# A change to a kernel

A Trainium2 kernel in raw Bass. Each change is traced through the code before it is run; then its result is given, and at the end why.

## The inputs

From the reference program:

~~~python
D_MODEL = 1024
BATCH = 1
SEQ = 1024
DEPTH = 2
N_A = DEPTH // 2
N_B = DEPTH - N_A
HEAD_DIM = 64
N_MAIN_HEADS = 12
D_MAIN = N_MAIN_HEADS * HEAD_DIM
N_MEM_HEADS = 4
D_MEMH = N_MEM_HEADS * HEAD_DIM
D_MIX = D_MAIN + D_MEMH
MEM_LEN = 256
D_DECAY_LORA = 64
D_AAA_LORA = 64
D_GATE_LORA = 160
D_SHIFT = 3 * D_MAIN + D_DECAY_LORA + D_AAA_LORA + D_GATE_LORA
D_IN_A = D_SHIFT + D_MEMH
D_IN_B = 2 * D_MAIN + D_MEMH
D_KV = 2 * D_MAIN + N_MAIN_HEADS
D_FF = 256 * (-(-8 * D_MODEL // (3 * 256)))
BLOCK_Q = 128
RMS_EPS = 1e-6
GN_EPS = 64e-5
ATTN_SCALE = HEAD_DIM ** -0.5
NEG_INF = -1e30
kernel_name = "rwkv7_fox_yoco_memory_hybrid"
_drawn_inputs = setup_inputs
def setup_inputs(seed: int = 0) -> dict:
    key = jax.random.key(seed)
    ks = iter(jax.random.split(key, 40))
    f32 = jnp.float32
    def nrm(shape, scale):
        return jax.random.normal(next(ks), shape, f32) * scale
    def gain(shape):
        return 1.0 + nrm(shape, 0.02)
    d = D_MODEL
    return {
        "x": nrm((BATCH, SEQ, d), 1.0),
        "mem": nrm((BATCH, MEM_LEN, d), 1.0),
        "mix_norm": gain((DEPTH, d)),
        "w_out": nrm((DEPTH, D_MIX, d), 0.5 * D_MIX ** -0.5),
        "mem_norm": gain((DEPTH, d)),
        "w_mem_kv": nrm((DEPTH, d, 2 * D_MEMH), d ** -0.5),
        "mem_q_gain": gain((DEPTH, HEAD_DIM)),
        "mem_k_gain": gain((DEPTH, HEAD_DIM)),
        "ffn_norm": gain((DEPTH, d)),
        "w_gate_up": nrm((DEPTH, d, 2 * D_FF), d ** -0.5),
        "w_down": nrm((DEPTH, D_FF, d), 0.5 * D_FF ** -0.5),
        "a_w_in": nrm((N_A, d, D_IN_A), d ** -0.5),
        "a_mu": jax.random.uniform(next(ks), (N_A, D_SHIFT), f32),
        "a_w0": nrm((N_A, D_MAIN), 0.5),
        "a_w_up": nrm((N_A, D_DECAY_LORA, D_MAIN), 0.1),
        "a_a0": nrm((N_A, D_MAIN), 0.5),
        "a_a_up": nrm((N_A, D_AAA_LORA, D_MAIN), 0.5 * D_AAA_LORA ** -0.5),
        "a_g_up": nrm((N_A, D_GATE_LORA, D_MAIN), D_GATE_LORA ** -0.5),
        "a_k_k": 0.85 + nrm((N_A, D_MAIN), 0.05),
        "a_k_a": 1.0 + nrm((N_A, D_MAIN), 0.05),
        "a_r_k": nrm((N_A, N_MAIN_HEADS, HEAD_DIM), 0.1),
        "a_lnx_g": gain((N_A, D_MAIN)),
        "a_lnx_b": nrm((N_A, D_MAIN), 0.02),
        "kv_norm": gain((d,)),
        "w_kv": nrm((d, D_KV), d ** -0.5),
        "b_f": 2.0 + nrm((N_MAIN_HEADS,), 0.5),
        "k_gain": gain((HEAD_DIM,)),
        "b_w_in": nrm((N_B, d, D_IN_B), d ** -0.5),
        "b_q_gain": gain((N_B, HEAD_DIM)),
    }
def setup_inputs(seed=0):
    import zlib
    import numpy as np
    out = dict(_drawn_inputs(seed))
    spreads = {}
    factors = {'mix_norm': 5.516,
     'mem_norm': 27.988,
     'mem_q_gain': 27.265,
     'mem_k_gain': 28.731,
     'ffn_norm': 20.93,
     'a_k_k': 64.0,
     'a_k_a': 3.89,
     'a_lnx_g': 64.0,
     'a_lnx_b': 64.0,
     'kv_norm': 50.464,
     'k_gain': 155.452,
     'b_q_gain': 51.049,
     'a_w0': 2.811,
     'a_w_up': 3.545,
     'b_f': 9.479}
    for name, (base, spread) in spreads.items():
        noise = np.random.default_rng([zlib.crc32(name.encode()), seed]).standard_normal(out[name].shape)
        drawn = base * np.exp(spread * noise) if base else spread * noise
        out[name] = __import__('jax').numpy.asarray(drawn.astype(out[name].dtype))
    for name, factor in factors.items():
        out[name] = (out[name] * factor).astype(out[name].dtype)
    return out
~~~

## The kernel

This version passes the check below. Parts that the changes do not touch are left out, as marked.

~~~python
from contextlib import ExitStack
from collections import namedtuple
import math
import numpy as np
import concourse.bass as bass
from concourse import mybir
ALU = mybir.AluOpType
ACT = mybir.ActivationFunctionType
F32 = mybir.dt.float32
F32R = mybir.dt.float32r
AX_X = mybir.AxisListType.X
P = 128
D = 1024
KT = D // P
T = 1024
TT = T // P
HALF = 512
M = 256
HD = 64
D_MAIN = 768
PAIRS = D_MAIN // P
MEM_PAIRS = 2
D_FF = 2816
# ... lines 24 to 26 left out
C = 64
# ... lines 28 to 30 left out
SCALE = HD ** -0.5
# ... lines 32 to 34 left out
PROJ_PAIRS = ([(("keys", c), ("vt", PAIRS + c)) for c in range(PAIRS)] + [(("head", 0), ("head", 1))]
              + [(("head", 2 + i), ("gate", PAIRS + i)) for i in range(2)] + [(("head", 12), ("head", 13))]
              + [(("head", 4 + i), ("gate", PAIRS + 2 + i)) for i in range(2)] + [(("gate", 10), ("gate", 11))])
# ... lines 38 to 40 left out
def shape_constants():
    i = np.arange(P)
    r, c = i[:, None], i[None, :]
    same = (r // C) == (c // C)
    same64 = np.arange(P)[:, None] % C
    col64 = np.arange(C)[None, :]
# ... lines 47 to 52 stand in the diff
        "upto": same64 <= col64,
        "pair0": (same64 == col64 + 1) & (same64 % 2 == 1),
    }
    for l in range(LEVELS + 1):
        b = 1 << l
        cols[f"join{l}"] = ((col64 // b) % 2 == 1) & ((same64 // b) == (col64 // b) - 1)
    out = {k: v.astype(np.float32) for k, v in cols.items()}
    out["future"] = np.where(c > r, np.float32(1e30), np.float32(0))
    out["heads"] = np.stack([(i < HD), (i >= HD)], 1).astype(np.float32)
    out["rms_eps"] = np.full((P, 1), RMS_EPS, np.float32)
    out["ones"] = np.ones((P, 1), np.float32)
    out["minus_half"] = np.full((P, 16), -0.5, np.float32)
    place, at = {}, 0
# ... lines 66 to 68 left out
    return np.concatenate(list(out.values()), 1), place
class Program:
# ... lines 71 to 74 left out
        self.ctx = ExitStack()
# ... lines 76 to 79 left out
    def phase_begins(self, name):
# ... lines 81 to 84 left out
        self.sums = self.sem("sums")
        self.root = self.sem("root")
# ... lines 87 to 108 left out
    def sb(self, ctx, name, shape, dt=F32, side="left"):
        return ctx.enter_context(self.nc.sbuf_tensor(name, shape, dt, side=side))
    def strip(self, w, row0, tiles, col0, cols=P):
        return (w[row0:row0 + tiles * P, col0:col0 + cols].rearrange("(k p) c -> p k c", p=P), tiles, cols)
    def list_units(self):
# ... lines 114 to 117 left out
        self.pairs = 0
# ... lines 119 to 146 left out
        for l in range(2):
# ... lines 148 to 158 left out
            for f in range(FT):
                gate, up = (self.strip(i["w_gate_up"][l], 0, KT, o + f * P) for o in (0, D_FF))
# ... lines 161 to 184 left out
    def load_strip(self, sp, s):
        src, tiles, cols, _ = self.strips[s]
        if s >= RAW:
            sp.wait_ge(self.w_lo, self.strips[s - RAW][3])
        sp.dma_start(self.raw[:, s % RAW, 0:tiles, 0:cols], src).then_inc(self.w_raw[s % RAW], 16)
# ... lines 190 to 199 left out
    def gain_half(self, act, s, half):
        _, tiles, cols, _ = self.strips[s]
# ... lines 202 to 209 left out
        for half in range(2):
# ... lines 211 to 266 left out
        bank = self.ps
        mm = None
        tiles = sum(unit.sizes)
# ... lines 270 to 297 left out
    def halves(self, hi, lo, width=T):
        n = min(width, HALF)
        return lambda which, k, part: (hi, lo)[which][:, k, part * n:(part + 1) * n]
    def product(self, pe, j, bank, block, start, stop):
        pe.wait_ge(self.w_lo, j + 1)
        r = j % RING
        for k in range(HK):
            for a, w in enumerate((self.whi, self.wlo)):
                for h in (self.bh, self.bl)[:2 - a]:
                    mm = self.nc.tensor.matmul(self.ps[:, bank, :], w[:, r, k, :], h[:, block, k, :],
                                               start=(start and k == 0 and a == 0 and h is self.bh),
                                               stop=(stop and k == HK - 1 and a == 1), skip_group_check=True)
        mm.then_inc(self.block_done, 1)
    def build(self):
        nc, ctx = self.nc, self.ctx
        with ctx:
            ins = self.ins
# ... lines 315 to 321 stand in the diff
            self.u_dram = dram("u_dram", (23, P, T))
            self.kv_dram = dram("kv_dram", (13, P, T))
            self.memk_dram = dram("memk_dram", (4, P, M))
            self.memv_dram = dram("memv_dram", (4, P, M))
            self.c_dram = dram("c_dram", (12, T))
            self.act_dram = dram("act_dram", (FT, P, T))
# ... lines 328 to 369 left out
    def const(self, name):
        a, b = self.place[name]
        return self.k[:, a:b]
    def mask_ht(self, name):
        return self.const(name).rearrange("p (a b c) -> p a b c", a=1, b=1).broadcast_to([P, 2, 2, C])
    def phase_load(self):
        nc, ins, ps = self.nc, self.ins, self.ps
        with ExitStack() as scope:
# ... lines 378 to 404 left out
            loads.append((at, 1, slice(0, 32), ins["a_mu"][0][20 * P:D_SHIFT].rearrange("(n p) -> n p", p=32)))
            mu_last = at
            at += 1
            for name, ap in (("mem_q_gain0", ins["mem_q_gain"][0]), ("mem_q_gain1", ins["mem_q_gain"][1]),
# ... lines 409 to 411 left out
                for h in range(2):
                    loads.append((at, 1, slice(h * HD, (h + 1) * HD), ap.rearrange("(n p) -> n p", p=HD)))
                at += 1
            self.place_params["b_f"] = at
            loads.append((at, 1, slice(0, 12), ins["b_f"].rearrange("(n p) -> n p", p=12)))
            at += 1
            rows = at
            assert rows <= P
            self.place_params["one_minus_mu"] = at
# ... lines 421 to 427 stand in the diff
            def _(sp):
                for t in range(TT):
# ... lines 430 to 435 left out
            def _(act):
                act.dma_start(self.k[:], ins["consts"]).then_inc(consts_in, 16)
                act.wait_ge(stage_zero, 1)
                for row, n, cols, src in loads[1::2]:
                    act.dma_start(stage[row:row + n, cols], src).then_inc(rows_in, 16)
# ... lines 441 to 463 left out
            def _(pe):
# ... lines 465 to 476 left out
                nc.tensor.transpose(ps[:, 4, 0:rows], stage[0:rows, :], self.const("ident")[0:rows, 0:rows]).then_inc(params_turned, 1)
            @block.gpsimd
            def _(pool):
                pool.wait_ge(stage_zero, 1)
                for row, n, cols, src in loads[0::2]:
                    pool.dma_start(stage[row:row + n, cols], src).then_inc(self.params_in, 16)
# ... lines 483 to 489 left out
    def norm_act(self, act, gain, sq):
        for k in range(KT):
            self.nc.scalar.activation(self.hh[:, k, :], self.X[:, k, :], ACT.Copy, scale=self.param(gain, k)).then_inc(self.h_hi, 1)
        for k in range(KT):
            if k >= 2:
                act.wait_ge(self.added, max(k - 2, 1))
            self.nc.scalar.activation(sq[:, k % 2, :], self.X[:, k, :], ACT.Square).then_inc(self.squared, 1)
        act.wait_ge(self.sums, 1)
        self.nc.scalar.activation(sq[:, 0, :], self.bank2(3), ACT.Sqrt, scale=1.0 / D, bias=self.const("rms_eps")).then_inc(self.root, 1)
    def norm_dve(self, dve, gain, sq, rms):
        nc, ps = self.nc, self.ps
# ... lines 501 to 504 left out
        for k in range(1, KT):
# ... lines 506 to 508 left out
            nc.vector.tensor_tensor(rms[:], sq[:, 0, :] if k == 1 else rms[:], sq[:, k % 2, :], ALU.add).then_inc(self.added, 1)
        dve.wait_ge(self.root, 1)
        nc.vector.reciprocal(rms[:], sq[:, 0, :]).then_inc(self.rms_out, 1)
        dve.wait_ge(self.rms_out, 1)
    def norm_before(self, pe, i, rms):
        def before(k):
            if i == 0:
                pe.wait_ge(self.h_lo, k + 1)
            elif k == 0:
# ... lines 518 to 521 left out
                mm.then_inc(self.sums, 1)
        return before if i in (0, 2) else None
# ... lines 524 to 541 left out
    def norm_work(self, ctx, name, rms=None):
        return dict(sq=self.sb(ctx, f"sq_{name}", [P, 2, T]),
                    rms=rms or self.sb(ctx, f"rms_{name}", [P, T]), scaled=self.sb(ctx, f"scaled_{name}", [P, 2, T]),
                    evac=self.sb(ctx, f"evac_{name}", [P, 3, T]))
    def norm_and_gemm(self, block, name, plan, work, gain):
        nc, ps = self.nc, self.ps
        sq, rms, scaled, evac = (work[n] for n in ("sq", "rms", "scaled", "evac"))
# ... lines 549 to 559 left out
        ahead, sums_least, runs_set = sem("ahead"), sem("sums_least"), sem("runs_set")
# ... lines 561 to 566 left out
        head_sq, head_sums, head_root, head_rn, head_out = (sem("head_" + m) for m in ("sq", "sums", "root", "rn", "out"))
        gate_in, soft = sem("gate_in"), sem("soft")
        mem_sq, mem_sums, mem_ms, mem_rn, mem_bc, mem_hi, mem_lo, mem_out = (
            sem("mem_" + m) for m in ("sq", "sums", "ms", "rn", "bc", "hi", "lo", "out"))
        kinds = [kind for kind, _ in plan]
        before = lambda i, kind: kinds[:i].count(kind)
# ... lines 573 to 576 left out
        def head_gain(i):
            kind, c = plan[i]
            if kind == "keys":
                return self.param("k_gain")
            if kind == "memk":
                return self.param(f"mem_k_gain{c[0]}")
            if has_mem:
                return self.param("mem_q_gain0")
            return self.param("b_q_gain" if c < PAIRS else "mem_q_gain1")
# ... lines 586 to 613 left out
        def first_products(pe, i, k):
            mmul = nc.tensor.matmul
            if (i, k) == (n - 3, 0):
                pe.wait_ge(head_root, len(heads))
# ... lines 618 to 622 left out
            elif (i, k) == (n - 3, 3):
                pe.wait_ge(sums_least, 1)
                pe.wait_ge(f["lora_ready"], 1)
                pe.wait_ge(ahead, 3 * 16)
                for j in range(2):
                    mmul(ps[:, 6 + j, :], self.X[0:HD, 6, 0:P], lora[0:HD, at_half(j)], start=True, stop=True).then_inc(f["z_mm"], 1)
            elif (i, k) in ((n - 3, 6), (n - 2, 4)):
# ... lines 630 to 632 left out
                for j in range(2):
                    if not p:
                        pe.wait_ge(f["z_act"], j + 1)
                    mmul(ps[:, 6 + j, :], self.X[HD:P, 6, p * P:(p + 1) * P], lora[HD:P, at_half(j)], start=True, stop=True).then_inc(f["a_mm"], 1)
# ... lines 637 to 646 left out
            elif (i, k) == (n - 1, 0):
                pe.wait_ge(f["rk_done"], 1)
                for j in range(2):
                    pe.wait_ge(f["a_act"], j + 3)
                    mmul(ps[:, 6 + j, :], self.const("pairsum"), tmp[:, at_half(j)], start=True, stop=True).then_inc(f["rk_sum"], 1)
        def first_activations(act, i):
            activate = nc.scalar.activation
            if i == n - 5:
                landed(act, 18)
                activate(lora[0:HD, :], lora[0:HD, :], ACT.Tanh).then_inc(f["lora_ready"], 1)
# ... lines 657 to 659 left out
                act.wait_ge(ahead, 3 * 16)
                activate(tmp, rates[:, 1, :], ACT.Square, scale=self.param("a_k_k", 1)).then_inc(f["kk_sq"], 1)
            elif i == n - 4:
                for j in range(2):
                    act.wait_ge(f["z_mm"], j + 1)
                    activate(cum[:, at_half(j)], ps[:, 6 + j, :], ACT.Sigmoid, bias=self.param("a_w0", 0)).then_inc(f["z_act"], 1)
                act.wait_ge(mem_lo, 2)
                for j in range(2):
                    act.wait_ge(f["a_mm"], j + 1)
                    activate(a0[:, at_half(j)], ps[:, 6 + j, :], ACT.Sigmoid, bias=self.param("a_a0", 0)).then_inc(f["a_act"], 1)
            elif i == n - 3:
# ... lines 671 to 677 left out
                activate(tmp, a0, ACT.Identity, scale=self.param("a_k_a", 0), bias=self.param("one_minus_k_a", 0)).then_inc(f["rate_done"], 1)
                activate(self.X[:, 6, D_MAIN:D_MAIN + 16], chunks(dec)[:, :, C - 1], ACT.Copy).then_inc(f["decay_kept"], 1)
                for j in range(2):
                    act.wait_ge(f["a_mm"], j + 3)
                    activate(rates[:, 1, at_half(j)], ps[:, 6 + j, :], ACT.Sigmoid, bias=self.param("a_a0", 1)).then_inc(f["a_act"], 1)
# ... lines 683 to 719 left out
        def _(sp):
# ... lines 721 to 723 left out
            for i in range(n + 2):
# ... lines 725 to 731 left out
                if kinds[i] in ("vt", "gate"):
                    sp.wait_ge(act_formed, before(i, kinds[i]) + 1)
                elif kinds[i] == "shift":
                    sp.wait_ge(formed, before(i, "shift") + 1)
                elif i in heads:
                    sp.wait_ge(head_out, heads.index(i) + 1)
# ... lines 738 to 741 left out
                if has_mem and i == n - 6:
                    for row, weights in ((0, "a_w_up"), (HD, "a_a_up")):
                        sp.dma_start(self.X[row:row + HD, 6, 0:D_MAIN], self.ins[weights][0]).then_inc(ahead, 16)
                    landed(sp, 7)
                    sp.wait_ge(mem_lo, 2)
                    sp.dma_start(self.rates[:, 1, :], self.u_dram[7]).then_inc(ahead, 16)
                dst, src = target(i)
                sp.dma_start(dst, src).then_inc(stored[i % 3], 16)
            if has_mem:
                sp.wait_ge(ahead, 3 * 16)
# ... lines 752 to 756 left out
        def _(pool):
            for j in range(split_from, split_to):
                if has_mem and j == self.first_block(s0 + MEM_SUM + 5):
                    pool.wait_ge(mem_ms, 1)
                    nc.gpsimd.tensor_tensor(self.mem_small[:, 2, :], self.mem_small[:, 1, :], self.const("minus_half")[:, 0:2], ALU.pow).then_inc(mem_rn, 1)
                self.split_block(pool, j)
            if has_mem:
                pool.wait_ge(sums_least, 1)
                for p in range(2):
                    nc.gpsimd.tensor_tensor(small[:, 32 + 16 * p:48 + 16 * p], small[:, 16 * p:16 * p + 16], self.const("minus_half"), ALU.pow).then_inc(f["kk_rn"], 1)
        @block.scalar
        def _(act):
            link = self.linker(act, soft)
            self.norm_act(act, gain, sq)
            for i, (kind, c) in enumerate(plan[:taken]):
                if i in mem_prep:
                    l = mem_prep[i]
                    if l == 0:
                        act.wait_ge(self.rms_out, 1)
                        for b in range(2):
                            nc.scalar.activation(sq[:, b, :], self.mem_t[:, 4 * b:4 * b + 4, :].rearrange("p k m -> p (k m)"), ACT.Square).then_inc(mem_sq, 1)
# ... lines 778 to 791 left out
                if i in heads:
# ... lines 793 to 798 left out
                    if j >= 2:
                        act.wait_ge(head_out, j - 1)
                    nc.scalar.activation(sq[:, j % 2, 0:w], evac[:, i % 3, 0:w], ACT.Square).then_inc(head_sq, 1)
                for v in turned_after(i):
                    act.wait_ge(v_turned, before(v, "vt") + 1)
# ... lines 804 to 806 left out
                if i in heads:
                    act.wait_ge(head_sums, j + 1)
                    nc.scalar.activation(sq[:, j % 2, 0:w], self.bank2(3)[:, 0:w], ACT.Sqrt, scale=1.0 / HD,
                                         bias=self.const("rms_eps")).then_inc(head_root, 1)
                if kind == "f":
# ... lines 812 to 814 left out
                    nc.scalar.activation(sq[0:12, 0, :], sq[0:12, 0, :], ACT.Ln, bias=1.0).then_inc(soft, 1)
# ... lines 816 to 818 left out
        def _(dve):
# ... lines 820 to 823 left out
            for i, (kind, c) in enumerate(plan[:taken]):
# ... lines 825 to 843 left out
                if kind == "shift":
# ... lines 845 to 849 left out
                    nc.vector.scalar_tensor_tensor(
                        out=out[:, 1:T], in0=scaled[:, j % 2, 0:T - 1], scalar=mu, in1=out[:, 1:T], op0=ALU.mult, op1=ALU.add).then_inc(formed, 1)
# ... lines 852 to 863 left out
                elif kind == "f":
                    nc.vector.tensor_tensor(sq[0:12, 1, :], u[0:12, :], rms[0:12, :], ALU.mult).then_inc(gate_in, 1)
                    dve.wait_ge(gate_in, 1)
                    nc.vector.tensor_scalar(sq[0:12, 1, :], sq[0:12, 1, :], self.param("b_f")[0:12, :], None, ALU.add).then_inc(gate_in, 1)
# ... lines 868 to 875 left out
                if i in heads:
                    j, w = heads.index(i), M if kind == "memk" else T
                    dve.wait_ge(head_root, j + 1)
                    nc.vector.reciprocal(sq[:, j % 2, 0:w], sq[:, j % 2, 0:w]).then_inc(head_rn, 1)
                    dve.wait_ge(head_rn, j + 1)
                    nc.vector.scalar_tensor_tensor(out=out[:, 0:w], in0=out[:, 0:w], scalar=head_gain(i), in1=sq[:, j % 2, 0:w],
                                                   op0=ALU.mult, op1=ALU.mult).then_inc(head_out, 1)
# ... lines 883 to 885 left out
        def _(pe):
            def head_sum(i):
                j, w = heads.index(i), M if kinds[i] == "memk" else T
                pe.wait_ge(head_sq, j + 1)
                pe.wait_ge(head_root, j)
                if turned_before(i + 1):
                    pe.wait_ge(act_formed, turned_before(i + 1))
                for at in range(0, w, HALF):
                    mm = nc.tensor.matmul(ps[:, 6 + at // HALF, 0:min(HALF, w)], self.const("pairsum"), sq[:, j % 2, at:min(at + HALF, w)], start=True, stop=True)
                mm.then_inc(head_sums, 1)
            def before_k(i):
                norm = self.norm_before(pe, i, rms)
                def before(k):
# ... lines 899 to 905 left out
            for i, (kind, c) in enumerate(plan):
# ... lines 907 to 915 left out
                for v in turned_after(i):
# ... lines 917 to 919 left out
                    pe.wait_ge(head_root, sum(1 for h in heads if h + 1 <= i))
# ... lines 921 to 931 left out
                if i == MEM_SPREAD:
                    pe.wait_ge(mem_rn, 1)
                    for t in range(2):
                        mm = nc.tensor.matmul(ps[:, 6, t * P:(t + 1) * P], self.mem_small[:, 2, t:t + 1].broadcast_to([P, P]),
                                              self.const("ident"), start=True, stop=True)
# ... lines 937 to 940 left out
    def phase_project(self):
        nc, ps, X, st, bh, bl, tokens = self.nc, self.ps, self.X, self.st, self.bh, self.bl, self.tokens
        u0, end = self.first["proj"], self.first["out1"]
        N = len(PROJ_PAIRS)
# ... lines 945 to 947 left out
        H1, H2 = slice(0, HALF), slice(HALF, T)
        T2, T1, T3, T4 = X[:, HK:KT, H2], X[:, 0:HK, H2], X[:, 0:HK, H1], X[:, HK:KT, H1]
# ... lines 950 to 955 stand in the diff
        two = lambda x: x.rearrange("p (a c) -> p a c", a=2)
        first = lambda p: self.first_block(u0 + p)
        pairs = [None] + PROJ_PAIRS
        pair_holds = lambda p, kind, c: (kind, c) in pairs[p]
        heads = [(p, i) for p in range(1, N + 1) for i in range(2) if pairs[p][i][0] in ("keys", "head")]
        heads_of = lambda p: [j for j, (q, _) in enumerate(heads) if q == p]
        values = [p for p in range(1, N + 1) if pairs[p][1][0] == "vt"]
        gates = [(p, i) for p in range(1, N + 1) for i in range(2) if pairs[p][i][0] == "gate"]
        scalings = [(p, i) for p in range(1, N + 1) for i in range(2)]
        scale_no = lambda p, i: scalings.index((p, i)) + 1
        head_gain = lambda kind, c: self.param("k_gain" if kind == "keys" else "b_q_gain" if c < PAIRS else "mem_q_gain1")
        with ExitStack() as ctx:
            self.phase_begins("proj")
            sg = self.sem
            t_formed, t_hi, t_lo = sg("t_formed"), sg("t_hi"), sg("t_lo")
# ... lines 971 to 977 stand in the diff
            block = ctx.enter_context(nc.Block())
            @block.sync
            def _(sp):
                def store(p, i):
                    kind, c = pairs[p][i]
                    if kind in ("keys", "head"):
                        sp.wait_ge(head_out, heads.index((p, i)) + 1)
                    elif kind == "vt":
                        sp.wait_ge(v_out, values.index(p) + 1)
# ... lines 987 to 990 left out
                def first_operands():
                    sp.wait_ge(f_stored, 16)
                    wanted = [max(p for p in range(1, N + 1) if pair_holds(p, kind, c)) for kind, c in
                              (("keys", 0), ("vt", PAIRS), ("head", 0), ("gate", PAIRS))]
# ... lines 995 to 1029 left out
            def _(act):
# ... lines 1031 to 1037 left out
                def square_head(j):
                    p, i = heads[j]
                    act.wait_ge(scaled, scale_no(p, i))
                    if j >= 2:
                        act.wait_ge(head_out, j - 1)
# ... lines 1043 to 1049 stand in the diff
                def snap(p, i, part, bank):
                    copy(out(p, i)[:, part, :], ps[:, bank, :]).then_inc(snapped, 1)
                copy(bh[:, 1:6:4, HK - 1, :], two(X[:, KT - 1, :])).then_inc(self.h_hi, 1)
# ... lines 1053 to 1056 left out
                act.wait_ge(self.sums, 1)
                nc.scalar.activation(tokens[:, 0, :], ps[:, 6, 0:TT], ACT.Sqrt, scale=1.0 / D, bias=self.const("rms_eps")).then_inc(self.root, 1)
# ... lines 1059 to 1063 left out
                self.cast_block(act, first(1) + 6)
                act.wait_ge(rms_spread, 1)
                act.wait_ge(t_lo, 4)
# ... lines 1067 to 1073 stand in the diff
                            self.cast_block(act, j + 7 + i)
                    def gain_part(i):
                        if p + 2 <= N:
                            self.gain_half(act, self.units[u0 + p + 2].strips[i // 2], i % 2)
                    act.wait_ge(self.block_done, j + 1)
                    if p <= 2:
                        act.wait_ge(t_lo, 2)
                    else:
# ... lines 1082 to 1092 stand in the diff
                    ahead(2)
                    gain_part(1)
                    act.wait_ge(self.block_done, j + 4)
                    if p <= 2:
                        act.wait_ge(t_lo, 1)
                    else:
                        act.wait_ge(stored[p % 2][1], 16 * ((p - 1) // 2))
# ... lines 1100 to 1113 stand in the diff
                        act.wait_ge(f_in, 2)
                        nc.scalar.activation(f_soft, two(f_log), ACT.Abs).then_inc(f_part, 1)
                        act.wait_ge(f_part, 1)
                        nc.scalar.activation(f_soft, f_soft, ACT.Exp, scale=-1.0).then_inc(f_part, 1)
                    if p == 2:
                        act.wait_ge(f_part, 2)
                        nc.scalar.activation(f_soft, f_soft, ACT.Ln, bias=1.0).then_inc(f_part, 1)
                    if own:
                        square_head(own[0])
                    if p == N:
                        open_gate(N, 0)
                    act.wait_ge(self.block_done, j + 7)
                    snap(p, 1, 0, b)
                    ahead(6)
                open_gate(N, 1)
            @block.vector
            def _(dve):
                tt = nc.vector.tensor_tensor
                def sum_rest(n):
                    dve.wait_ge(t_hi, (2, 1, 3, 4)[n])
                    b, x = sums_of[n]
                    tt(bl[:, b, :, :], x, bh[:, b, :, :].bitcast(F32), ALU.subtract).then_inc(t_lo, 1)
# ... lines 1136 to 1141 left out
                def scale(p, i):
                    if i == 0:
                        dve.wait_ge(summed, 3 * p)
                    else:
                        dve.wait_ge(snapped, 4 * p)
# ... lines 1147 to 1158 stand in the diff
                dve.wait_ge(self.squared, 1)
                tt(acc, acc, square, ALU.add).then_inc(self.added, 1)
                self.early_sums(dve, u0 + 1)
# ... lines 1162 to 1167 left out
                dve.wait_ge(self.root, 1)
                nc.vector.reciprocal(tokens[:, 1, :], tokens[:, 0, :]).then_inc(self.rms_out, 1)
# ... lines 1170 to 1175 left out
                tt(two(f_log), ps[0:12, 0:2, :], rms[0:12], ALU.mult).then_inc(f_in, 1)
                dve.wait_ge(f_in, 1)
                nc.vector.tensor_scalar(f_log, f_log, self.param("b_f")[0:12, :], None, ALU.add).then_inc(f_in, 1)
# ... lines 1179 to 1201 stand in the diff
                        nc.vector.scalar_tensor_tensor(out=two(f_log), in0=two(f_log), scalar=0.0, in1=f_soft,
                                                       op0=ALU.min, op1=ALU.subtract).then_inc(f_in, 1)
                        dve.wait_ge(f_in, 4)
# ... lines 1205 to 1210 left out
            def _(pe):
# ... lines 1212 to 1215 left out
                def before_k(k):
                    if k == 5:
                        pe.wait_ge(self.added, 1)
                        for t in range(TT):
                            mm = mmul(ps[:, 6, t:t + 1], acc[:, t * P:(t + 1) * P], self.const("ones"), start=True, stop=True)
# ... lines 1221 to 1240 stand in the diff
                        mm = nc.tensor.transpose(ps[:, 6 + t // 4, (t % 4) * P:(t % 4 + 1) * P],
                                                 out(p, 1)[:, t // 4, (t % 4) * P:(t % 4 + 1) * P], self.const("ident"))
                    mm.then_inc(v_turned, 1)
                self.plain_gemm(pe, u0, base(0), operand, before_k=before_k)
                pe.wait_ge(self.rms_out, 1)
                for t in range(TT):
                    mm = mmul(ps[:, 6 + t // 4, (t % 4) * P:(t % 4 + 1) * P], tokens[:, 1, t:t + 1].broadcast_to([P, P]),
                              self.const("ident"), start=True, stop=True)
# ... lines 1249 to 1280 stand in the diff
        nc, ins, ps = self.nc, self.ins, self.ps
        STEPS = T // 256
        S = PAIRS * STEPS
        NC = T // C
        with ExitStack() as ctx:
# ... lines 1286 to 1298 left out
            runs = sb("runs", [P, T])
# ... lines 1300 to 1307 left out
            tmp, sq = sb("tmp", [P, T]), sb("sq_r", [P, T])
# ... lines 1309 to 1343 left out
            half = (slice(0, C), slice(C, P))
# ... lines 1345 to 1349 left out
            sums = ps[:, 6, 4 * C:4 * C + 16]
# ... lines 1351 to 1394 left out
            def _(pe):
# ... lines 1396 to 1400 left out
                def head_sums(j, to):
# ... lines 1402 to 1440 left out
                def gate_product(p, j):
                    cols = slice(p * P, (p + 1) * P)
# ... lines 1443 to 1640 left out
            def _(act):
                copy = lambda out, x: nc.scalar.activation(out, x, ACT.Copy)
                def decay_sigmoid(p, j):
                    act.wait_ge(z_mm, 2 * p + j + 1)
                    act.wait_ge(cum_free, p)
                    nc.scalar.activation(cum[:, at_half(j)], side(j, True), ACT.Sigmoid, bias=self.param("a_w0", p)).then_inc(z_act, 1)
                def rate_sigmoid(p, j):
                    act.wait_ge(piece_mm, 5 * STEPS * (p - 1))
                    act.wait_ge(a_mm, 2 * p + j + 1)
                    nc.scalar.activation(a[:, p % 2, at_half(j)], side(j, True), ACT.Sigmoid, bias=self.param("a_a0", p)).then_inc(a_act, 1)
                def kk_square(p):
# ... lines 1652 to 1655 left out
                    nc.scalar.activation(sq[:], key(p), ACT.Square, scale=self.param("a_k_k", p)).then_inc(kk_sq, 1)
# ... lines 1657 to 1663 left out
                def key_rate(p):
# ... lines 1665 to 1667 left out
                    nc.scalar.activation(tmp[:], a[:, p % 2, :], ACT.Identity, scale=self.param("a_k_a", p),
                                         bias=self.param("one_minus_k_a", p)).then_inc(rate_done, 1)
# ... lines 1670 to 1674 left out
                def group_square(p, j):
# ... lines 1676 to 1678 left out
                    nc.scalar.activation(sq[:, at], y[:, p % 2, at], ACT.Square).then_inc(gn_sq, 1)
                def group_form(p, j):
                    act.wait_ge(gn_scaled, 2 * p + j + 1)
                    now = y[:, p % 2, at_half(j)]
                    nc.scalar.activation(now, now, ACT.Identity, scale=self.param("a_lnx_g", p), bias=self.param("a_lnx_b", p)).then_inc(gn_formed, 1)
# ... lines 1684 to 2018 left out
    def spread(self, cols, slot, tiles=TT):
        nc, ps = self.nc, self.ps
# ... lines 2021 to 2030 left out
    def phase_fox(self):
        nc, ps = self.nc, self.ps
        with ExitStack() as ctx:
            sb = lambda n, shape: self.sb(ctx, f"fox_{n}", shape)
            self.phase_begins("fox")
            sg = self.sem
            q, k, v, gate, decay = zip(*(self.fox_operands(b) for b in range(2)))
# ... lines 2038 to 2042 left out
            scale = sb("scale", [P, 2, HALF])
# ... lines 2044 to 2046 left out
            shared, spread, scaled, summed, stored = sg("shared"), sg("spread"), sg("scaled"), sg("summed"), sg("stored")
            block = ctx.enter_context(nc.Block())
            units = [(p, t) for p in range(PAIRS) for t in (7, 3, 6, 2, 5, 1, 4, 0)]
            N = len(units)
# ... lines 2051 to 2087 left out
            def _(pe):
# ... lines 2089 to 2101 left out
                def values(n):
# ... lines 2103 to 2233 left out
    def phase_mem_attention(self, layer):
        nc, ps = self.nc, self.ps
        name = f"mem{layer}"
        with ExitStack() as ctx:
            sb = lambda n, shape: self.sb(ctx, f"{name}_{n}", shape)
            self.phase_begins(name)
            sg = self.sem
# ... lines 2241 to 2245 left out
            scale = sb("scale", [P, 2, HALF])
            scored, lowest, exped = sg("scored"), sg("lowest"), sg("exped")
            turned, copied = sg("turned"), sg("copied")
            shared, spread, scaled, summed, stored = sg("shared"), sg("spread"), sg("scaled"), sg("summed"), sg("stored")
# ... lines 2250 to 2253 left out
            N = len(units)
# ... lines 2255 to 2267 left out
            def _(pe):
# ... lines 2269 to 2285 left out
                def values(n):
# ... lines 2287 to 2370 left out
    def phase_out_and_ffn(self, l, scope, kept_scope):
        nc, ps = self.nc, self.ps
# ... lines 2373 to 2375 left out
        with ExitStack() as ctx:
            self.alloc_h(ctx, f"o{l}")
            sq = self.sb(ctx, f"sq_o{l}", [P, 2, T])
# ... lines 2379 to 2435 left out
    def phase_ffn(self, l, acc, scope, kept_scope):
        nc, ps, X, st = self.nc, self.ps, self.X, self.st
# ... lines 2438 to 2449 left out
        with ExitStack() as ctx:
# ... lines 2451 to 2455 left out
            sg = self.sem
            rms_spread, t_formed, t_hi, t_lo = sg("rms_spread"), sg("t_formed"), sg("t_hi"), sg("t_lo")
            snapped, summed, scaled, silu_done = sg("snapped"), sg("summed"), sg("scaled"), sg("silu")
# ... lines 2459 to 2465 left out
            gate = lambda f: X[:, 4 + 2 * (f % 2):6 + 2 * (f % 2), H2]
# ... lines 2467 to 2520 left out
            def _(act):
# ... lines 2522 to 2564 left out
                for f in range(1, FT):
                    j, b = first(f), base(f + 1)
                    def ahead(*blocks):
                        for i in blocks:
                            if f + 1 < FT:
                                self.cast_block(act, j + 7 + i)
                            elif i < groups[0][1]:
                                cast_tile(i)
# ... lines 2573 to 2781 left out
        nc, ps = self.nc, self.ps
# ... lines 2783 to 2833 left out
~~~

## The check

Each version is built for the chip and then run in the instruction-level simulator with its race detector on. The run must end, and the outputs must be finite and agree with the reference within bounds. A version can fail by a data race, a semaphore race, a deadlock, NaN or inf, wrong values, a read of memory that it has not written, or a refusal by the build. The simulator fills memory that was never written with NaN and refuses most reads of bytes that still belong to an earlier tile.

## Change 1, to the kernel above

~~~diff
--- before.py
+++ after.py
@@ -47,6 +47,7 @@
     cols = {
         "ident": (r == c),
         "pairsum": (r // HD) == (c // HD),
+        "spread16": np.float32(1 / 16) * ((r % 32) // 16 == c // HD),
         "centre": (r == c) - np.float32(1 / HD) * ((r // HD) == (c // HD)),
         "ident64": same64 == col64,
         "before": same64 < col64,
@@ -315,7 +316,7 @@
             self.X = self.sb(ctx, "x_res", [P, KT, T])
             n = ins["consts"].shape[1]
             self.k = self.sb(ctx, "consts_sb", [P, n])
-            self.params = self.sb(ctx, "params_sb", [P, 192])
+            self.params = self.sb(ctx, "params_sb", [P, 160])
             self.ps = ctx.enter_context(nc.psum_tensor("ps", [P, 8, HALF], F32))
             dram = lambda name, shape: nc.dram_tensor(name, shape, F32, kind="Internal").ap()
             self.x_dram = dram("x_dram", (P, KT, T))
@@ -421,7 +422,7 @@
             at += 21
             self.place_params["one_minus_k_a"] = at
             at += PAIRS
-            assert at <= 192
+            assert at <= 160
             def turned_to(t):
                 return self.X[:, :, t * P:(t + 1) * P] if t < TT else self.mem_t[:, :, (t - TT) * P:(t - TT + 1) * P]
             @block.sync
@@ -950,6 +951,8 @@
         sums_of = ((2, T2), (3, T1), (4, T3), (6, T4))
         out = lambda p, i: X[:, (4, 0)[i] + 2 * (p % 2):(6, 2)[i] + 2 * (p % 2), H2]
         head_work = lambda j: X[:, 2 * (j % 2):2 * (j % 2) + 2, H1]
+        QUARTER = T // 4
+        head_roots = lambda j: head_work(j)[:, 0, 0:QUARTER]
         rms, f_soft = X[:, 4:6, H1], X[0:12, 6:8, H1]
         f_log, f_ones = acc[0:12, :], square[0:12, :]
         base = lambda e: 3 * (e % 2)
@@ -971,7 +974,7 @@
             rms_spread, rms_kept = sg("rms_spread"), sg("rms_kept")
             f_in, f_part, f_out = sg("f_in"), sg("f_part"), sg("f_out")
             snapped, summed, scaled = sg("snapped"), sg("summed"), sg("scaled")
-            head_sq, head_sums, head_root, head_rn, head_out = (sg("head_" + n) for n in ("sq", "sums", "root", "rn", "out"))
+            head_sq, head_sums, head_root, head_rn, head_spread, head_out = (sg("head_" + n) for n in ("sq", "sums", "root", "rn", "spread", "out"))
             v_turned, v_out, gate_out = sg("v_turned"), sg("v_out"), sg("gate_out")
             stored = [[sg(f"stored{r}_{i}") for i in range(2)] for r in range(2)]
             f_stored = sg("f_stored")
@@ -1043,7 +1046,7 @@
                     nc.scalar.activation(head_work(j), out(p, i), ACT.Square).then_inc(head_sq, 1)
                 def root_head(j):
                     act.wait_ge(head_sums, j + 1)
-                    nc.scalar.activation(head_work(j), ps[:, 6:8, :], ACT.Sqrt, scale=1.0 / HD, bias=self.const("rms_eps")).then_inc(head_root, 1)
+                    nc.scalar.activation(head_roots(j), ps[:, 6, 0:QUARTER], ACT.Sqrt, scale=1.0 / HD, bias=self.const("rms_eps")).then_inc(head_root, 1)
                 def open_gate(p, i):
                     act.wait_ge(scaled, scale_no(p, i))
                     nc.scalar.activation(out(p, i), out(p, i), ACT.Sigmoid).then_inc(gate_out, 1)
@@ -1067,7 +1070,7 @@
                 copy(rms, ps[:, 6:8, :]).then_inc(rms_kept, 1)
                 for p in range(1, N + 1):
                     j, b = first(p), base(p)
-                    before, own = heads_of(p - 1), heads_of(p)
+                    before, own, held = heads_of(p - 1), heads_of(p), len(heads_of(p - 2)) == 2
                     kinds = [kind for kind, _ in pairs[p - 1]] if p > 1 else []
                     def ahead(i):
                         if p < N:
@@ -1082,11 +1085,13 @@
                         act.wait_ge(stored[p % 2][0], 16 * ((p - 1) // 2))
                     snap(p, 0, 0, b)
                     ahead(0)
-                    if before:
+                    if before and not held:
                         root_head(before[0])
                     if len(before) == 2:
                         square_head(before[1])
                     ahead(1)
+                    if before and held:
+                        root_head(before[0])
                     gain_part(0)
                     act.wait_ge(self.block_done, j + 3)
                     snap(p, 0, 1, b)
@@ -1100,14 +1105,14 @@
                     snap(p, 1, 1, b + 1)
                     ahead(3)
                     gain_part(2)
+                    if "gate" in kinds:
+                        open_gate(p - 1, 1)
+                    ahead(4)
                     if len(before) == 2:
                         root_head(before[1])
-                    if "gate" in kinds:
-                        open_gate(p - 1, 1)
                     if "vt" in kinds:
                         act.wait_ge(v_turned, values.index(p - 1) + 1)
                         copy(out(p - 1, 1), ps[:, 6:8, :]).then_inc(v_out, 1)
-                    ahead(4)
                     gain_part(3)
                     ahead(5)
                     if p == 1:
@@ -1147,12 +1152,13 @@
                         dve.wait_ge(summed, 3 * p - 1)
                     dve.wait_ge(rms_kept, 1)
                     tt(out(p, i), out(p, i), rms, ALU.mult).then_inc(scaled, 1)
+                def invert_head(j):
+                    dve.wait_ge(head_root, j + 1)
+                    nc.vector.reciprocal(head_roots(j), head_roots(j)).then_inc(head_rn, 1)
                 def finish_head(j):
                     p, i = heads[j]
-                    dve.wait_ge(head_root, j + 1)
-                    nc.vector.reciprocal(head_work(j), head_work(j)).then_inc(head_rn, 1)
-                    dve.wait_ge(head_rn, j + 1)
-                    nc.vector.scalar_tensor_tensor(out=out(p, i), in0=out(p, i), scalar=head_gain(*pairs[p][i]), in1=head_work(j),
+                    dve.wait_ge(head_spread, 2 * j + 2)
+                    nc.vector.scalar_tensor_tensor(out=out(p, i), in0=out(p, i), scalar=head_gain(*pairs[p][i]), in1=ps[:, 6:8, :],
                                                    op0=ALU.mult, op1=ALU.mult).then_inc(head_out, 1)
                 dve.wait_ge(self.h_hi, 1)
                 tt(bl[:, 1:6:4, HK - 1, :], two(X[:, KT - 1, :]), bh[:, 1:6:4, HK - 1, :].bitcast(F32), ALU.subtract).then_inc(self.h_lo, 1)
@@ -1179,23 +1185,31 @@
                 nc.vector.memset(f_ones, 1.0).then_inc(f_in, 1)
                 for p in range(1, N + 1):
                     j, b = first(p), base(p)
-                    before = heads_of(p - 1)
+                    before, late = heads_of(p - 1), heads_of(p - 2)
                     if p > 1:
                         scale(p - 1, 1)
                     if p < N:
                         self.early_sums(dve, u0 + p + 1)
-                    if before:
-                        finish_head(before[0])
+                    if len(late) == 2:
+                        finish_head(late[1])
+                    elif before:
+                        invert_head(before[0])
                     dve.wait_ge(self.block_done, j + 2)
                     dve.wait_ge(snapped, 4 * p - 3)
                     tt(out(p, 0)[:, 0, :], out(p, 0)[:, 0, :], ps[:, b + 2, :], ALU.add).then_inc(summed, 1)
                     if p < N:
                         self.late_sums(dve, u0 + p + 1)
+                    if before and len(late) == 2:
+                        invert_head(before[0])
+                    elif before:
+                        finish_head(before[0])
                     dve.wait_ge(self.block_done, j + 5)
                     dve.wait_ge(snapped, 4 * p - 1)
                     tt(out(p, 1)[:, 1, :], out(p, 1)[:, 1, :], ps[:, b, :], ALU.add).then_inc(summed, 1)
+                    if before and len(late) == 2:
+                        finish_head(before[0])
                     if len(before) == 2:
-                        finish_head(before[1])
+                        invert_head(before[1])
                     if p == 3:
                         dve.wait_ge(f_part, 3)
                         dve.wait_ge(f_in, 3)
@@ -1221,20 +1235,32 @@
                         mm.then_inc(self.sums, 1)
                     if k == KT - 1:
                         pe.wait_ge(self.h_lo, 1)
+                cols = (slice(0, QUARTER), slice(QUARTER, HALF))
+                rows = lambda h, q: slice(64 * h + 32 * q, 64 * h + 32 * (q + 1))
                 def head_sum(j):
                     pe.wait_ge(head_sq, j + 1)
                     pe.wait_ge(rms_kept, 1)
                     if j:
-                        pe.wait_ge(head_root, j)
+                        pe.wait_ge(head_out, j)
                     turned = sum(p < heads[j][0] for p in values)
                     if turned:
                         pe.wait_ge(v_out, turned)
-                    for half in range(2):
-                        mm = mmul(ps[:, 6 + half, :], self.const("pairsum"), head_work(j)[:, half, :], start=True, stop=True)
+                    for h in range(2):
+                        for q in range(2):
+                            mm = mmul(ps[rows(h, q), 6, 0:QUARTER], self.const("pairsum")[:, HD - 16:HD + 16], head_work(j)[:, h, cols[q]],
+                                      start=True, stop=True)
                     mm.then_inc(head_sums, 1)
+                def spread_head(j, q):
+                    if q == 0:
+                        pe.wait_ge(head_rn, j + 1)
+                    else:
+                        pe.wait_ge(head_spread, 2 * j + 1)
+                    for h in range(2):
+                        mm = mmul(ps[:, 6 + h, cols[q]], self.const("spread16")[rows(h, q), :], head_roots(j)[rows(h, q), :], start=True, stop=True)
+                    mm.then_inc(head_spread, 1)
                 def turn_values(p):
                     pe.wait_ge(scaled, scale_no(p, 1))
-                    pe.wait_ge(head_root, heads_of(p)[-1] + 1)
+                    pe.wait_ge(head_out, heads_of(p)[-1] + 1)
                     if values.index(p):
                         pe.wait_ge(v_out, values.index(p))
                     for t in range(TT):
@@ -1249,32 +1275,47 @@
                 mm.then_inc(rms_spread, 1)
                 for p in range(1, N + 1):
                     j, b = first(p), base(p)
-                    before = heads_of(p - 1)
+                    before, late = heads_of(p - 1), heads_of(p - 2)
+                    held = int(len(late) == 2)
+                    assert not (held and len(before) == 2)
+                    def heads_after(i):
+                        if held and i == 0:
+                            spread_head(late[1], 1)
+                        if before and i == held:
+                            head_sum(before[0])
+                        if before and i in (2 + held, 3 + held):
+                            spread_head(before[0], i - 2 - held)
+                        if i == 4 + held and p - 1 in values:
+                            turn_values(p - 1)
+                        if i == 4 and len(before) == 2:
+                            head_sum(before[1])
+                        if i == 6 and len(before) == 2:
+                            spread_head(before[1], 0)
                     if p == 2:
                         pe.wait_ge(f_in, 1)
                     if p > 2:
                         pe.wait_ge(snapped, 4 * (p - 2))
                         pe.wait_ge(summed, 3 * (p - 2))
                     self.product(pe, j, b, 0, True, False)
-                    if before:
-                        head_sum(before[0])
+                    heads_after(0)
                     self.product(pe, j + 1, b + 2, 1, True, True)
+                    heads_after(1)
                     pe.wait_ge(t_lo, 2)
                     pe.wait_ge(snapped, 4 * p - 3)
                     self.product(pe, j + 2, b, 2, False, False)
+                    heads_after(2)
                     self.product(pe, j + 3, b + 1, 3, True, False)
-                    if len(before) == 2:
-                        head_sum(before[1])
-                    if p - 1 in values:
-                        turn_values(p - 1)
+                    heads_after(3)
                     pe.wait_ge(t_lo, 3)
                     pe.wait_ge(snapped, 4 * p - 2)
                     self.product(pe, j + 4, b, 4, False, False)
+                    heads_after(4)
                     pe.wait_ge(snapped, 4 * p - 1)
                     self.product(pe, j + 5, b + 1, 5, False, True)
                     pe.wait_ge(t_lo, 4)
                     pe.wait_ge(summed, 3 * p - 1)
                     self.product(pe, j + 6, b, 6, False, True)
+                    heads_after(6)
         self.block_upto, self.raw_upto = split_to, self.raw_upto + len(loads)
         self.phase_over()
     def phase_rwkv(self):
~~~

### Trace

1. The hunks, in order.
- Constants: adds `spread16`, 128 columns.
- `params_sb` and its assertion: 192 becomes 160.
- `phase_project` gains `QUARTER` = 256 and `head_roots(j)`, the first 256 columns of `head_work(j)`.
- New semaphore `head_spread`.
- ACT: the root covers bank 6, columns 0:256. Some `root_head` calls move, and `ahead(4)` moves up.
- DVE: `finish_head` splits into `invert_head` and `finish_head`, which now reads banks 6:8.
- PE: `head_sum` makes four 32-row products in bank 6. `spread_head` writes banks 6 and 7. `turn_values` waits on `head_out`. `heads_after(i)` sets the order.

2. Parameter and constant sizes. `rows <= P` holds before 21 and 6 columns are added, so `at` is at most 128+27 = 155, within 160. `spread16` adds 512 bytes per partition and `params_sb` gives back 128, a growth of 384. It is in `cols`, so it reaches `out` and `place` under its name and the `consts` DMA writes it.

3. Are the values right? `pairsum[:, 48:80]` has 16 columns of head half 0 and 16 of half 1. Each product puts 32 rows at partition 64h+32q, from `head_work[:, h, cols[q]]`. The four quadrants 0, 32, 64, 96 hold (0,0), (0,1), (1,0), (1,1). ACT roots all 128 rows by 256 columns. The spread takes the same 32 rows. For output partition c, `(r % 32)//16 == c//HD` picks 16 equal rows weighted 1/16. It lands at bank 6+h, `cols[q]`, the original position. The inverse root is recovered; scale 1/HD and the bias are unchanged.

4. Operand legality. The Trainium skill (TensorE, packing) gives tile starts 0/32/64/96 for row and column tiles, so K=32 at 96 and output partition 96 stand. `finish_head` has one PSUM tensor (`ps[:, 6:8, :]`), one SBUF tensor and a pointer scalar; shapes are [128,2,512]. Every write is fp32 and no product crosses a bank.

5. Could row tiles collide in one bank? The Trainium skill (PSUM) says that TensorE writes from different row tiles to one bank collide. In `spread_head(j,0)`, row tile 0 goes to bank 6 and tile 64 to bank 7. `spread_head(j,1)` uses tiles 32 and 96 on the same two banks, and first waits `head_spread >= 2*j+1`, the completion of q=0. The next user of bank 6 is `head_sum(j+1)` or `turn_values`, each behind `head_out`, itself behind both spreads. The sum's four products share full-height rows and use separate column tiles. The collision closes. `start=True` for q=1 clears bits only; the q=0 data stays.

6. Are the sums still being read when q=0 overwrites bank 6? The chain is `head_sums` j+1, root, `head_root`, reciprocal, `head_rn` j+1, spread. ACT has finished by then. Bank 7's previous reader is the rms copy, a value copy or a finish: `head_sum` waits `rms_kept`, `v_out` and `head_out` >= j. Closed.

7. Is `head_work` reused early? `square_head(j)` waits `head_out >= j-1`, which is head j-2 finished and thus its spreads read. The in-place root follows the sum products, whose last one posts `head_sums`, and the Trainium skill says matmuls complete in order. Closed.

8. Schedule. N=13. Heads 0..5 belong to p=1..6, 6 and 7 to p=7, 8 to p=8, 9 to p=9, 10 and 11 to p=10, 12 to p=11, 13 to p=12. `held` is true at p=9 and p=12, where `before` has one head. Thus indices 1, 3, 4 of `heads_after` serve it, all called. `turn_values` needs i=4 at p=2..7, where `held` is 0. Index 5 is never needed.

9. First trip, p=2, j=first(2). PE: product j, sum of head 0, j+1, j+2, spread q0, j+3, spread q1, j+4, turn, j+5, j+6. DVE inverts before its first sum and finishes after `late_sums`. `head_spread` reaches 2, needing product j+3, which asks for nothing DVE does after the finish. `turn_values(1)` then waits `head_out` 1, already on its way. ACT copies the value after `ahead(4)`. If that cast needs block j+4 done, product j+4 precedes the turn. No cycle.

10. Middle trip, p=8. DVE: invert 6, finish 6, invert 7. PE sums head 7 after j+4, needing `head_out` 7, which finish 6 gives. ACT roots it after `ahead(4)`. PE spreads 7 q0 after j+6, `head_spread` 15. At p=9, after product j, q1 makes 16. DVE there runs finish 7 first, `head_out` 8, which releases sum 8 after j+1. ACT roots 8 after `ahead(1)`; DVE inverts it after `late_sums`; spreads follow j+3 and j+4 (17, 18); finish 8 follows the second sum. Each counter rises in head order.

11. Does delayed storing trap a pair? `snap(9,1,1)` needs the store of (7,1), hence `head_out` 8, available after p=9's first product. `snap(10,0,0)` needs (8,0), hence `head_out` 9, finished in p=9. Neither depends on the later snap. Whether SP holds a strip load behind such a store depends on left-out lines 995 to 1029. For (7,1), the root already stood after `gain_part(2)`, so that strip cannot be behind it. For (8,0), finish 8 now follows the third snap, after `gain_part(1)`, and the order against that load is not printed. This stays a small residual risk.

12. Last trips. At p=12, finish 11, invert 12, finish 12. At p=13, `late=[12]` has one head, so invert 13 comes early and finish 13 before the second sum. All 14 heads finish and nothing is owed after the loop. `heads_of(-1)` at p=1 is empty.

13. The riskiest new access is the q=1 write to bank 6 from another row tile; `pe.wait_ge(head_spread, 2 * j + 1)` closes it. Buffer reuse, values and the printed waits hold. The only open point is the unprinted SP order in the held pairs. The forecast is a pass.

Verdict before the run: it passes the check (chance of passing: 82 in 100).

### Result

The version passed the check. It also gave the right result on a Trainium2 chip.

## Why change 1 passed

A near version failed with a data race:

~~~text
PsumBankConflict: PSUM bank conflict (core 0): PE WRITE(ps) and the earlier PE WRITE(ps) both use PSUM bank 6, partitions 0-31, and nothing orders them: the earlier instruction is PE instruction #10922 and engine PE is only synchronized with PE instructions through #10897. PSUM collision: two Tensor Engine matmuls from different row tiles (stationary operands at SBUF partitions 0 and 32, tiling mode 32x128) write the same PSUM bank quadrant (partitions 0-127 and 0-127) without ordering. The PE array runs different row tiles of one tiling mode concurrently; on trn2 this is NRT error 1004 (PSUM_COLLISION) at 4 or more fp32 columns per matmul and silently wrong sums at 1-2 columns.
[cut]
~~~

From that version to this one (the hunks that bear on the fault; 4 others are left out):

~~~diff
--- before.py
+++ after.py
@@ -1156,5 +1158,5 @@
                 def finish_head(j):
                     p, i = heads[j]
-                    dve.wait_ge(head_spread, j + 1)
+                    dve.wait_ge(head_spread, 2 * j + 2)
                     nc.vector.scalar_tensor_tensor(out=out(p, i), in0=out(p, i), scalar=head_gain(*pairs[p][i]), in1=ps[:, 6:8, :],
                                                    op0=ALU.mult, op1=ALU.mult).then_inc(head_out, 1)
@@ -1230,6 +1236,6 @@
                     if k == KT - 1:
                         pe.wait_ge(self.h_lo, 1)
-                quarters = [(i, head_work_at) for i, head_work_at in enumerate([(h, c) for h in range(2) for c in (slice(0, QUARTER), slice(QUARTER, HALF))])]
-                rows = lambda i: slice(32 * i, 32 * (i + 1))
+                cols = (slice(0, QUARTER), slice(QUARTER, HALF))
+                rows = lambda h, q: slice(64 * h + 32 * q, 64 * h + 32 * (q + 1))
                 def head_sum(j):
                     pe.wait_ge(head_sq, j + 1)
@@ -1240,11 +1246,16 @@
                     if turned:
                         pe.wait_ge(v_out, turned)
-                    for i, (h, cols) in quarters:
-                        mm = mmul(ps[rows(i), 6, 0:QUARTER], self.const("pairsum")[:, HD - 16:HD + 16], head_work(j)[:, h, cols], start=True, stop=True)
+                    for h in range(2):
+                        for q in range(2):
+                            mm = mmul(ps[rows(h, q), 6, 0:QUARTER], self.const("pairsum")[:, HD - 16:HD + 16], head_work(j)[:, h, cols[q]],
+                                      start=True, stop=True)
                     mm.then_inc(head_sums, 1)
-                def spread_head(j):
-                    pe.wait_ge(head_rn, j + 1)
-                    for i, (h, cols) in quarters[::2] + quarters[1::2]:
-                        mm = mmul(ps[:, 6 + h, cols], self.const("spread16")[rows(i), :], head_roots(j)[rows(i), :], start=True, stop=True)
+                def spread_head(j, q):
+                    if q == 0:
+                        pe.wait_ge(head_rn, j + 1)
+                    else:
+                        pe.wait_ge(head_spread, 2 * j + 1)
+                    for h in range(2):
+                        mm = mmul(ps[:, 6 + h, cols[q]], self.const("spread16")[rows(h, q), :], head_roots(j)[rows(h, q), :], start=True, stop=True)
                     mm.then_inc(head_spread, 1)
                 def turn_values(p):
@@ -1265,5 +1276,20 @@
                 for p in range(1, N + 1):
                     j, b = first(p), base(p)
-                    before = heads_of(p - 1)
+                    before, late = heads_of(p - 1), heads_of(p - 2)
+                    held = int(len(late) == 2)
+                    assert not (held and len(before) == 2)
+                    def heads_after(i):
+                        if held and i == 0:
+                            spread_head(late[1], 1)
+                        if before and i == held:
+                            head_sum(before[0])
+                        if before and i in (2 + held, 3 + held):
+                            spread_head(before[0], i - 2 - held)
+                        if i == 4 + held and p - 1 in values:
+                            turn_values(p - 1)
+                        if i == 4 and len(before) == 2:
+                            head_sum(before[1])
+                        if i == 6 and len(before) == 2:
+                            spread_head(before[1], 0)
                     if p == 2:
                         pe.wait_ge(f_in, 1)
@@ -1272,20 +1298,17 @@
                         pe.wait_ge(summed, 3 * (p - 2))
                     self.product(pe, j, b, 0, True, False)
-                    if before:
-                        head_sum(before[0])
+                    heads_after(0)
                     self.product(pe, j + 1, b + 2, 1, True, True)
+                    heads_after(1)
                     pe.wait_ge(t_lo, 2)
                     pe.wait_ge(snapped, 4 * p - 3)
                     self.product(pe, j + 2, b, 2, False, False)
-                    if before:
-                        spread_head(before[0])
+                    heads_after(2)
                     self.product(pe, j + 3, b + 1, 3, True, False)
+                    heads_after(3)
                     pe.wait_ge(t_lo, 3)
                     pe.wait_ge(snapped, 4 * p - 2)
                     self.product(pe, j + 4, b, 4, False, False)
-                    if len(before) == 2:
-                        head_sum(before[1])
-                    if p - 1 in values:
-                        turn_values(p - 1)
+                    heads_after(4)
                     pe.wait_ge(snapped, 4 * p - 1)
                     self.product(pe, j + 5, b + 1, 5, False, True)
@@ -1293,6 +1316,5 @@
                     pe.wait_ge(summed, 3 * p - 1)
                     self.product(pe, j + 6, b, 6, False, True)
-                    if len(before) == 2:
-                        spread_head(before[1])
+                    heads_after(6)
         self.block_upto, self.raw_upto = split_to, self.raw_upto + len(loads)
         self.phase_over()
~~~

The place most likely to break is `spread_head`. Its output fills banks 6 and 7 from four 32-row stationary slices, and each bank takes two row tiles: 0 and 32 in bank 6, 64 and 96 in bank 7. The skill page on PSUM states the deciding rule, and the message repeats it: matmuls from different row tiles of one tiling mode must not write one bank quadrant concurrently, even at disjoint columns, and queue order does not prevent it.

The near version issued all four in one run, `quarters[::2] + quarters[1::2]`, with only the opening `head_rn` wait. Its message names bank 6 and stationary partitions 0 and 32. That fits the first and third matmuls of one call (likely, since the instructions are known by number only).

The passing version splits the call. For q=1 PE first executes `pe.wait_ge(head_spread, 2 * j + 1)`. The increment is on q=0's last matmul, in bank 7. Matmuls complete in program order, so bank 6's matmul is finished too. Within one q the two tiles use different banks. `head_sum` and `turn_values` wait on `head_out`, which follows `head_spread` 2j+2, so the next writers are ordered as well. `head_sum` itself uses full-height rows, hence one row tile. The chip run also gave the right result.

The trace in hindsight. Step 5 decided it: it placed tiles 0/64 and 32/96, found the shared banks and quoted the wait between them. Recounted: 14 heads, held pairs at p=9 and p=12, `head_spread` 15 and 16 for head 7, 17 and 18 for head 8, at most 155 parameter columns, 384 bytes of growth. Step 11 rested on the left-out store and load order of SP; its claim that the strip "cannot be behind it" was inferred, not read. The pass settles that no deadlock arises there in this version, and that the cast in step 9 closes no cycle, though not whether it waits for block j+4.

To carry over. When a full-height matmul is split into 32-row slices, list row tile and PSUM bank for each, and require a completion wait or an explicit drain between different row tiles of one tiling mode that write the same bank quadrant, even at disjoint columns.
